# A change to a kernel

A Trainium2 kernel in raw Bass. Each change is traced through the code before it is run; then its result is given, and at the end why.

## The inputs

From the reference program:

~~~python
D_MODEL = 1024
BATCH = 1
SEQ = 512
DEPTH = 1
MIX_W = 1024
CONV_K = 3
CONV_GROUPS = 8
N_HEADS = 16
HEAD_DIM = 64
N_KV = 4
HPG = N_HEADS // N_KV
KV_W = N_KV * HEAD_DIM
L_CMP = 32
STRIDE_CMP = 16
CMP_HIDDEN = 128
L_SEL = 64
N_SEL_BLOCKS = 16
WINDOW = 512
Q_BLOCK = 16
CHUNK = 128
GM_GROUPS = 8
GM_GW = MIX_W // GM_GROUPS
N_BRANCH = 3
EPS = 1e-6
NEG = -1e30
A_OFF = 0
A_COLS = 4 * MIX_W
B_OFF = A_OFF + A_COLS
B_COLS = 2 * MIX_W + 6 * KV_W + 3 * N_HEADS
C_OFF = B_OFF + B_COLS
C_COLS = 3 * MIX_W
G_OFF = C_OFF + C_COLS
G_COLS = N_BRANCH * D_MODEL
IN_COLS = G_OFF + G_COLS
_first_inputs = first_inputs
_narrow_inputs = first_inputs
N_META = 16
BLOCK_Q = 128
SB_HEADS = 4
SP_HEADS = 4
IDX_HEADS = 8
IDX_DIM = 32
TOPK_MAX = 256
DF_HEADS = 4
N_BUCKETS = 32
MAX_DISTANCE = 128
N_BIAS_HEADS = SP_HEADS + DF_HEADS
D_FF = 2816
CONV_WIDTH = 3
NEG_INF = -1e30
SB_W = SB_HEADS * HEAD_DIM
SP_W = SP_HEADS * HEAD_DIM
DF_W = DF_HEADS * 2 * HEAD_DIM
D_IN = sum(SPLITS)
def setup_inputs(seed=0):
    out = dict(first_inputs(seed))
    for name, value in second_inputs(seed + 1).items():
        if name != "x":
            out[name + "_2"] = value
    for name, value in third_inputs(seed + 2).items():
        if name != "x":
            out[name + "_3"] = value
    return out
def setup_inputs(seed=0):
    import zlib
    import numpy as np
    out = dict(_drawn_inputs(seed))
    spreads = {}
    factors = {'lam_k1_2': 4.607,
     'norm_mix_g_3': 2.684,
     'fox_q_norm_g_3': 2.842,
     'fox_k_norm_g_3': 10.315,
     'conv_norm_g_3': 4.849,
     'conv_norm_b_3': 12.338,
     'norm_ffn_g_3': 3.605,
     'ffn_dw_b_3': 2.993}
    for name, (base, spread) in spreads.items():
        noise = np.random.default_rng([zlib.crc32(name.encode()), seed]).standard_normal(out[name].shape)
        drawn = base * np.exp(spread * noise) if base else spread * noise
        out[name] = __import__('jax').numpy.asarray(drawn.astype(out[name].dtype))
    for name, factor in factors.items():
        out[name] = (out[name] * factor).astype(out[name].dtype)
    return out
~~~

## The kernel

This version passes the check below. Parts that the changes do not touch are left out, as marked.

~~~python
import math
from contextlib import ExitStack, contextmanager
import numpy as np
import concourse.bass as bass
from concourse import mybir
F32 = mybir.dt.float32
F32R = mybir.dt.float32r
ALU = mybir.AluOpType
ACT = mybir.ActivationFunctionType
AX_X = mybir.AxisListType.X
P = 128
D = 1024
KT = D // P
S = 512
# ... lines 15 to 26 left out
FFT = D_FF // P
# ... lines 28 to 36 left out
    def __init__(self, eng, done, base=0):
        self.eng, self.done, self.base, self.n = eng, done, base, 0
    def link(self, ins):
        self.n += 1
        ins.then_inc(self.done, 1)
        self.eng.wait_ge(self.done, self.base + self.n)
# ... lines 43 to 51 left out
    def __init__(self, hi, lo):
        self.hi, self.lo = hi, lo
    def tile(self, t, T, rows=P):
        return self.hi[0:rows, t, 0:T], self.lo[0:rows, t, 0:T]
class WeightStream:
    def __init__(self, nc, ctx, stream):
        self.stream, self.total = stream, stream.shape[0]
        self.raw = ctx.enter_context(nc.sbuf_tensor("weights_raw", [P, RAW, KT * P], F32))
        self.hi = ctx.enter_context(nc.sbuf_tensor("weights_hi", [P, CUT, KT * P], F32R))
        self.lo = ctx.enter_context(nc.sbuf_tensor("weights_lo", [P, CUT, KT * P], F32R))
        self.raw_in = [nc.alloc_semaphore(f"weights_raw_in{i}") for i in range(RAW)]
        self.hi_done = nc.alloc_semaphore("weights_hi_done")
        self.lo_done = nc.alloc_semaphore("weights_lo_done")
        self.used = nc.alloc_semaphore("weights_used")
        self.next = 0
    def take(self, n):
        first, self.next = self.next, self.next + n
        return first
    def load(self, sp, first, c):
        at = first + c
# ... lines 72 to 78 left out
        at = first + c
# ... lines 80 to 86 left out
        at = first + c
# ... lines 88 to 104 left out
def phase(nc, run=None):
# ... lines 106 to 110 left out
        def sbuf(name, shape, dtype=F32):
            return ctx.enter_context(nc.sbuf_tensor(f"{name}_{nc.next_id()}", shape, dtype))
        def psum(name, shape):
            return ctx.enter_context(nc.psum_tensor(f"{name}_{nc.next_id()}", shape, F32))
# ... lines 115 to 120 left out
    def __init__(self, nc, block, sems):
        self.block, self.sems = block, sems
        self.arrived = nc.alloc_semaphore(f"arrived_{nc.next_id()}")
        self.sems.append(self.arrived)
        self.edges, self.dense = 0, None
# ... lines 126 to 130 left out
    def lanes(self, order, lanes, lead=0):
        dense = lanes[0] if isinstance(lanes[0], Dense) else None
# ... lines 133 to 166 left out
        self.dense = dense
# ... lines 168 to 175 left out
    slots, fetches = 0, False
# ... lines 177 to 188 left out
    for lane, (weights, begin, end) in enumerate(spans):
        at, total = 0.0, sum(weights)
# ... lines 191 to 224 left out
    def __init__(self, at, opens, closes, ks, products, act=None, dve=None, store=None, act_after=0, dve_after=0):
        self.at, self.opens, self.closes, self.ks, self.products = at, opens, closes, ks, products
        self.act, self.dve, self.store, self.act_after, self.dve_after = act, dve, store, act_after, dve_after
class Dense(Lane):
    def __init__(self, sem, psum, ws, units, chunks, banks=2, abreast=1, acc=None):
        self.ws, self.units, self.banks, self.abreast = ws, units, banks, abreast
        self.first = ws.take(chunks)
        self.products_done = sem("products_done")
        self.taken = [sem(f"taken{i}") for i in range(banks)]
        self.acc = psum("acc", [P, banks, 512]) if acc is None else acc
        self.slots = sum(unit.ks for unit in units) + 1
# ... lines 236 to 297 left out
        at = sorted((k + (behind if u == self.abreast - 1 else 0), u, k) for u, unit in enumerate(early) for k in range(unit.ks))
# ... lines 299 to 350 left out
def feature_units(ws, at, source, n, w, act=None, dve=None, store=None, ready=None, act_after=0, dve_after=0):
# ... lines 352 to 365 left out
def token_units(ws, at, source, tok, act, ready=None):
# ... lines 367 to 384 left out
    def __init__(self, sem, sbuf, psum, k, A, heads, dim, n, w, rows=P, gains=None):
        self.k, self.A, self.heads, self.dim, self.n, self.w, self.rows, self.gains = k, A, heads, dim, n, w, rows, gains
# ... lines 387 to 395 left out
        self.scale = sbuf("scale", [self.groups, n * w])
        self.sums = psum("sums", [P, n, 512])
        self.wide = psum("wide", [P, n, 512])
        self.slots = 2 * len(heads) + 4
# ... lines 400 to 463 left out
    def __init__(self, q, keys, table, values, gate=None, extra=None, penalty=None):
        self.q, self.keys, self.table, self.values = q, keys, table, values
        self.gate, self.extra, self.penalty = gate, extra, penalty
        self.nq, self.nk = q.shape[1], keys.shape[1]
        self.blocks = [(c, min(P, self.nk - c)) for c in range(0, self.nk, P)]
class PairAttend(Lane):
    ITEMS, TURN, WEIGH = 4, 3, 4
    def __init__(self, sem, sbuf, psum, k, groups, wide, longest, tables=None, score_sets=1):
# ... lines 472 to 499 left out
        self.slots = N + self.WEIGH + 1
# ... lines 501 to 658 left out
def spliced(slots, marks):
    order, done = [], 0
    for mark in marks:
        order += [0] * (min(mark, slots) - done) + [1]
        done = min(mark, slots)
    return order + [0] * (slots - done)
class Norm(Lane):
    def __init__(self, sem, sbuf, k, A, source, T, n, w, ready, sums, wide, scale, cut=None, held=None, total=None):
        self.k, self.A, self.source, self.T, self.n, self.w, self.ready = k, A, source, T, n, w, ready
        self.sums, self.wide, self.scale, self.cut = sums, wide, scale, cut
# ... lines 669 to 671 left out
        self.hi_done, self.lo_even, self.lo_odd = sem("hi_done"), sem("lo_even"), sem("lo_odd")
# ... lines 673 to 677 left out
        self.slots = KT + 2
# ... lines 679 to 684 left out
    def act(self, act):
        for t in range(KT):
# ... lines 687 to 692 left out
            if self.cut is not None:
                gain, halves = self.cut
                act.activation(halves.hi[:, t, 0:self.T], self.source(t), ACT.Copy, scale=gain(t)).then_inc(self.hi_done, 1)
            yield
        yield
# ... lines 698 to 703 stand in the diff
        return eng.scalar_tensor_tensor(halves.lo[:, t, 0:self.T], self.source(t), gain(t), halves.hi[:, t, 0:self.T].bitcast(F32),
                                        ALU.mult, ALU.subtract)
    def pe(self, pe):
        G, quarter = self.k.select.shape[1] // 2, self.quarter
        first = 0 if self.total is None else KT - 2
# ... lines 709 to 730 left out
    def dve(self, dve):
        for t in range(KT):
            if self.cut is not None:
                self.rest(dve, t).then_inc(self.lo_even if t % 2 == 0 else self.lo_odd, 1)
# ... lines 735 to 748 left out
class Scaled(Lane):
    def __init__(self, sem, sbuf, source, gain, scale, halves, T):
        self.source, self.gain, self.scale, self.halves, self.T = source, gain, scale, halves, T
        self.scaled, self.hi_done, self.lo_even, self.lo_odd = sem("scaled"), sem("hi_done"), sem("lo_even"), sem("lo_odd")
        self.lo_first = sem("lo_first")
        self.full = sbuf("full", [P, 4, T])
        self.slots = KT + 1
        self.weights = [1] * self.slots
# ... lines 757 to 790 left out
    def __init__(self, sem, source, gain, scale, scale_ready, out):
        self.source, self.gain, self.scale, self.scale_ready, self.out = source, gain, scale, scale_ready, out
        self.scaled, self.even, self.odd = sem("scaled"), sem("even"), sem("odd")
        self.slots = KT
        self.weights = [1] * self.slots
# ... lines 796 to 812 left out
class Down(Lane):
    def __init__(self, sem, up, ws, source, out):
        self.up, self.ws, self.source, self.out = up, ws, source, out
        self.per = -(-FFT // KT)
        self.first = ws.take(KT * self.per)
        self.added = sem("added")
        self.acc = up.value_acc
        self.slots = KT * self.per + 1
        self.weights = [1] * self.slots
# ... lines 822 to 826 left out
        for i, c, at in self.chunks():
# ... lines 828 to 831 left out
        for i, c, at in self.chunks():
# ... lines 833 to 836 left out
        for i, c, at in self.chunks():
# ... lines 838 to 840 left out
    def pe(self, pe):
        for i, c, at in self.chunks():
# ... lines 843 to 845 left out
            elif c == 0:
                self.up.wait_bank(pe, i)
            for j in range(c * KT, min((c + 1) * KT, FFT)):
                if i == 0:
                    self.up.ready(pe, j)
                block = slice(j % KT * P, (j % KT + 1) * P)
# ... lines 852 to 860 left out
        for i, c, at in self.chunks():
# ... lines 862 to 867 left out
    return lambda t: buffer[:, t, offset:offset + n * w]
def tile_at(buffer, i, n, w, offset=0):
# ... lines 870 to 885 stand in the diff
    def wait_bank(self, pe, u):
        pe.wait_ge(self.step_done, FFT - self.U + u + 1)
    def ready(self, pe, j):
# ... lines 889 to 900 stand in the diff
                               ).then_inc(self.rest_done, 1)
            yield
    def pe(self, pe):
        for i in range(FFT):
# ... lines 905 to 913 stand in the diff
                        block = slice(t * P, (t + 1) * P)
                        h_hi, h_lo = self.h(t)
                        last = three_products(pe, acc, (self.ws.hi[:, slot, block], self.ws.lo[:, slot, block]), (h_hi[:, cols], h_lo[:, cols]),
                                              t == 0, t == KT - 1)
                last.then_inc(self.ws.used, 1)
# ... lines 919 to 925 stand in the diff
            yield
    def dve(self, dve):
        T, n, w, ahead = self.T, self.n, self.w, self.ahead
        chain = Chain(dve, self.link)
        chain.link(dve.memset(self.gate_pad[:, :, 0:2], 0.0))
        for i in range(FFT):
            u = i % self.U
# ... lines 933 to 939 stand in the diff
            dve.scalar_tensor_tensor(conv, pad[:, ahead + 2:ahead + 2 + S], taps[2], conv, ALU.mult, ALU.add).then_inc(self.conv_done, 1)
            dve.wait_ge(self.ws.used, self.first + 2 * i + 2)
            if i >= self.U:
                dve.wait_ge(self.rest_done, i - self.U + 1)
            chain.link(dve.tensor_tensor(full, self.value_acc[:, u], self.factor[:, ahead:], ALU.mult))
            dve.wait_ge(self.silu_done, i + 1)
# ... lines 946 to 961 stand in the diff
                run.lanes([0] * up.slots + [1 + lane for lane in order], [up, down, norm])
def halves_of(nc, ctx, name, tiles, T):
    return Halves(*(ctx.enter_context(nc.sbuf_tensor(f"{name}_{part}_{nc.next_id()}", [P, tiles, T], F32R)) for part in ("hi", "lo")))
class Opening(Lane):
    RING = 8
    def __init__(self, sem, sbuf, psum, k, A, ws, b, const, out, w):
        self.k, self.A, self.ws, self.b, self.const, self.out, self.w = k, A, ws, b, const, out, w
# ... lines 969 to 973 left out
        self.inverted, self.spread, self.scaled, self.hi_done = sem("inverted"), sem("spread"), sem("scaled"), sem("hi_done")
# ... lines 975 to 980 left out
        self.scale = sbuf("scale", [4, 2, w // 4])
        self.to_rows = sbuf("to_rows", [4, 4 * P])
        self.sums = psum("sums", [4, 512])
        self.wide = psum("wide", [P, 512])
        self.slots = 2 * KT + 4
# ... lines 986 to 988 left out
    def tile(self, i):
        return (i + KT) % (2 * KT) if i < 2 * KT else i
# ... lines 991 to 1125 left out
    def __init__(self, sem, opening):
        self.opening, self.gate_done = opening, sem("gate_done")
        self.slots = KT + 2
        self.weights = [1] * self.slots
# ... lines 1130 to 1146 left out
    def __init__(self, sem, tiles, ready):
        self.tiles, self.wait, self.done = tiles, ready, sem("done")
        self.slots = len(tiles)
        self.weights = [1] * self.slots
# ... lines 1151 to 1159 left out
    link = sem("link")
    xin, z, conv = sbuf("xin", [P, 2, S]), sbuf("z", [P, 2, S]), sbuf("conv", [P, S])
    pad = sbuf("pad", [P, 2, 2 + S])
# ... lines 1163 to 1199 left out
        self.A, self.kv, self.k_cmp, self.v_cmp = A, kv, k_cmp, v_cmp
# ... lines 1201 to 1206 left out
        self.hidden = sbuf("hidden", [P, 2, NKV * N_CMP])
        self.acc = psum("acc", [P, 2, 512])
        self.pos_acc = psum("pos_acc", [P, 512])
        self.out = psum("out", [P, 2, 512])
        self.slots = 16
# ... lines 1212 to 1268 left out
    slots, weights, fetches = 2, [1, 1], True
    def __init__(self, sem, k, A, distance, distance_cmp, gates, build, ready):
        self.k, self.A, self.distance, self.distance_cmp, self.gates, self.build, self.ready = k, A, distance, distance_cmp, gates, build, ready
        self.loaded, self.hidden, self.built = sem("loaded"), sem("hidden"), sem("built")
# ... lines 1273 to 1283 left out
        first = self.gates[:, 0, 0:3 * NH:3]
# ... lines 1285 to 1287 left out
    def __init__(self, sem, o, z, out):
        self.o, self.z, self.out = o, z, out
        self.opened, self.full_done, self.hi_done, self.lo_even, self.lo_odd = (
            sem("opened"), sem("full_done"), sem("hi_done"), sem("lo_even"), sem("lo_odd"))
        self.slots = KT + 2
        self.weights = [1] * self.slots
# ... lines 1294 to 1332 left out
    units = feature_units(ws, at, h, 1, S, act=open_gate(0)) + feature_units(ws, at + 1, h, 1, S, act=open_gate(1))
# ... lines 1334 to 1370 left out
        gates = sbuf("gates", [P, S // P, 3 * NH])
# ... lines 1372 to 1389 left out
        def take(p):
            if p < 2:
                return lambda act, t, rows, acc: act.activation(v_tok[0:rows, t, p * 2 * P:(p + 1) * 2 * P], acc, ACT.Copy)
            return lambda act, t, rows, acc: act.activation(gates[0:rows, t, :], acc[:, 0:3 * NH], ACT.Sigmoid)
# ... lines 1394 to 1424 left out
def gated_output(nc, run, ws, h, o, z, merged):
    with nc.sbuf_tensor(f"y_hi_{nc.next_id()}", [P, KT, S], F32R) as hi, nc.sbuf_tensor(f"y_lo_{nc.next_id()}", [P, KT, S], F32R) as lo:
        out = Halves(hi, lo)
        with phase(nc, run) as (sem, sbuf, psum):
            gate, link = sbuf("gate", [P, 2, S]), sem("link")
# ... lines 1430 to 1436 left out
        self.A, self.v_tok, self.ready, self.chunks = A, v_tok, ready, S // P
        self.loaded, self.masked, self.var_ready, self.root_done = sem("loaded"), sem("masked"), sem("var_ready"), sem("root_done")
        self.link, self.normed, self.mixed_ready, self.done = sem("link"), sem("normed"), sem("mixed_ready"), sem("done")
# ... lines 1440 to 1445 left out
        self.acc = psum("acc", [P, 2, self.chunks, P])
        self.slots = 1 + 2 * self.chunks + KT + 1
# ... lines 1448 to 1470 left out
        chain = Chain(dve, self.link)
# ... lines 1472 to 1505 left out
    def __init__(self, sem, tiles, factor, ready):
        self.tiles, self.factor, self.ready = tiles, factor, ready
        self.done = sem("done")
        self.slots = KT
        self.weights = [1] * self.slots
# ... lines 1511 to 1534 left out
        units = [unit for p in range(pairs) for unit in token_units(ws, 2 * p, h, S, values(p))]
# ... lines 1536 to 1538 left out
        dense = Dense(sem, psum, ws, units, 2 * pairs + 2 * KT)
        dense.weights = [0.5] * (values_of * KT) + [1] * (dense.slots - values_of * KT)
# ... lines 1541 to 1610 left out
class Stick(Lane):
# ... lines 1612 to 1704 left out
    def pool(self, pool):
        for _ in range(len(self.of_unit[0]) + 1):
            yield
        for u in range(self.U):
            half = self.units[u][1]
            blocks, first = self.kbs[half], self.steps_to[u]
            for j, n in enumerate(self.cum_of[half]):
# ... lines 1712 to 1722 left out
                else:
                    pool.wait_ge(self.cum_done, self.cums_to[u] + j)
                    ins = pool.tensor_tensor(total, self.cum[:, n % 2, :], self.soft[:, blocks[n], :], ALU.add)
# ... lines 1726 to 1831 left out
class TopKeys(Lane):
# ... lines 1833 to 1896 left out
    def dve(self, dve):
        chains = [Chain(dve, link) for link in self.links]
        yield
        for number, blocks in enumerate(self.pairs):
# ... lines 1901 to 1903 left out
            for i in self.jobs_of(blocks):
# ... lines 1905 to 1914 left out
                else:
                    dve.wait_ge(self.added, i)
                    ins = dve.scalar_tensor_tensor(s, self.relu[0:r, i % 2, 0:e - c], weight, s, ALU.mult, ALU.add)
# ... lines 1918 to 2027 left out
    def __init__(self, sem, sbuf, gates, first, n, w, ring=2, tiles=None):
        self.gates, self.first, self.n, self.w, self.ring = gates, first, n, w, ring
        self.stored = [sem(f"stored{i}") for i in range(ring)]
        self.tiles = sbuf("gate_tiles", [P, ring, n * w]) if tiles is None else tiles
        self.chunks = 0
    def units(self, ws, at, h):
        c, ring = self.chunks, self.ring
        self.chunks += 1
        def act(act, half, acc):
            if half == 0 and c >= ring:
                act.wait_ge(self.stored[c % ring], 16 * (c // ring))
            return act.activation(self.tiles[:, c % ring, half * self.w:(half + 1) * self.w], acc, ACT.Copy)
        def store(sp):
            sp.dma_start(self.gates[self.first + c], self.tiles[:, c % ring, :]).then_inc(self.stored[c % ring], 16)
        return feature_units(ws, at, h, self.n, self.w, act=act, store=store)
# ... lines 2043 to 2048 left out
    def __init__(self, store):
        self.store = store
        self.slots, self.weights = 1, [1]
# ... lines 2052 to 2055 left out
    def __init__(self, sem, tiles, pool_every=3):
        self.tiles, self.pool_every = tiles, pool_every
        self.hi_done, self.lo_dve, self.lo_pool = sem("hi_done"), sem("lo_dve"), sem("lo_pool")
        self.slots = len(tiles) + 1
        self.weights = [1] * self.slots
# ... lines 2061 to 2203 left out
def second_attention(nc, run, k, A, ws, halves, x, gain, scale, qm, subln, scratch, h_out, gates):
    n, w = N2, W2
    h = lambda t: halves.tile(t, T2)
    with ExitStack() as ctx:
# ... lines 2208 to 2215 left out
        def tile(dest, i):
            return lambda act, half, acc: act.activation(dest[:, i, half * w:(half + 1) * w], acc, ACT.Copy)
# ... lines 2218 to 2270 left out
        with phase(nc, run) as (sem, sbuf, psum):
            store = GateStore(sem, sbuf, gates, GATES_A, N2, W_OUT)
            units = [unit for c in range(GATES_B) for unit in store.units(ws, c, h_out)]
            dense = Dense(sem, psum, ws, units, GATES_B)
            attention = PairAttend(sem, sbuf, psum, k, groups, True, T2)
            run.lanes(paced((dense.weights, 0, 1), (attention.weights, 0, 1), ([1], 1, 1)), [dense, attention, StoredGates(store)], 2 * KT)
GATES_A, GATES_B, GATES_C = 6, 14, 3
def second_block(nc, k, A, ws, b, scratch):
    n, w = N2, W2
    x = tiles_of(b.x, n, w)
    norm, gate = k.at("attn_norm"), k.at("b_gate")
    ffn = k.at("ffn_norm")
    with run_of(nc) as run, ExitStack() as ctx:
        halves = halves_of(nc, ctx, "h", KT, T2)
        h_out = lambda t: (halves.hi[:, t, OUT:T2], halves.lo[:, t, OUT:T2])
        gates = scratch["gates"][:, :, 0:T_OUT]
        inner = ctx.enter_context(ExitStack())
        qm = inner.enter_context(nc.sbuf_tensor(f"qm_{nc.next_id()}", [P, QM2, T2], F32))
        small = inner.enter_context(nc.sbuf_tensor(f"subln_{nc.next_id()}", [P, 1], F32))
        second_attention(nc, run, k, A, ws, halves, x, lambda t: k.vec[:, norm + t:norm + t + 1], b.scale[:, :], qm, small[:, 0:1], scratch, h_out, gates)
        cuts = halves_of(nc, inner, "y", KT, T_OUT)
        queries = tiles_of(qm, n, w)
        with phase(nc, run) as (sem, sbuf, psum):
            store = GateStore(sem, sbuf, gates, GATES_A + GATES_B, N2, W_OUT)
            units = [unit for c in range(GATES_C) for unit in store.units(ws, c, h_out)]
            dense = Dense(sem, psum, ws, units, GATES_C)
            scaled = HeadNorm(sem, sbuf, psum, k, A, [(queries(DF_Q + head), small[:, 0:1]) for head in range(4)], P, n, w)
            cut = Cut(sem, [(qm[:, t, OUT:], *cuts.tile(t, T_OUT), (lambda act, t=t: act.wait_ge(scaled.done, t - DF_Q + 1)) if t >= DF_Q else None) for t in range(KT)])
# ... lines 2299 to 2307 stand in the diff
                if t == 0:
                    first.wait_free(pe)
                pe.wait_ge(merged.lo_done, t + 1)
            def add(i):
                def into(dve, half, acc):
                    part = b.x[:, i, OUT + half * W_OUT:OUT + (half + 1) * W_OUT]
                    return dve.tensor_tensor(part, part, acc, ALU.add)
                return into
            def tile_done(act, t):
# ... lines 2317 to 2333 stand in the diff
    at = np.concatenate([[0], np.cumsum(widths)])
    part = lambda i: w[:, at[i]:at[i + 1]]
# ... lines 2336 to 2351 left out
CONV_TILES = 2
GATES_D, GATES_E, GATES_F = 12, 4, 7
class Conv(Lane):
    def __init__(self, sem, sbuf, k, source, gate, out, ready, pace):
        self.k, self.source, self.gate, self.out, self.ready, self.pace = k, source, gate, out, ready, pace
        self.back = CONV_W - 1
        self.padded, self.conv_done = sem("padded"), sem("conv_done")
        self.pad = sbuf("pad", [P, CONV_TILES, self.back + S])
        self.slots = 1 + CONV_W
        self.weights = [1] * self.slots
    def dve(self, dve):
        dve.memset(self.pad[:, :, 0:self.back], 0.0).then_inc(self.padded, 1)
        self.ready(dve)
        for t in range(CONV_TILES):
            dve.tensor_tensor(self.pad[:, t, self.back:self.back + S], self.source[:, t, :], self.gate[:, t, :], ALU.mult).then_inc(self.padded, 1)
        dve.wait_ge(self.padded, 1 + CONV_TILES)
        yield
        for i in range(CONV_W):
            self.pace(dve, i)
            for t in range(CONV_TILES):
                piece = CONV_TILES * i + t
                conv, tap = self.out[:, t, :], self.k.one("dw_w", piece)
                if i == 0:
                    dve.tensor_scalar(conv, self.pad[:, t, 0:S], tap, self.k.one("dw_b", t), ALU.mult, ALU.add).then_inc(self.conv_done, 1)
                else:
                    dve.wait_ge(self.conv_done, piece - CONV_TILES + 1)
                    dve.scalar_tensor_tensor(conv, self.pad[:, t, i:i + S], tap, conv, ALU.mult, ALU.add).then_inc(self.conv_done, 1)
            yield
class Decays(Lane):
    fetches = True
    def __init__(self, sem, sbuf, A, hf, sums, ready):
        self.A, self.hf, self.sums, self.ready = A, hf, sums, ready
        self.loaded, self.link, self.log_done = sem("loaded"), sem("link"), sem("log_done")
        self.logs_done, self.key_done, self.summed = sem("logs_done"), sem("key_done"), sem("summed")
        self.resets = sbuf("resets", [P, S])
        self.slots = 5 + HG
        self.weights = [1] * self.slots
# ... lines 2389 to 2578 left out
        def take(head, l):
            n = head * (NL + 1) + 1 + l
            dve.wait_ge(self.pairs_ready, n + 1)
            dve.copy_predicated(self.pairs[:, head % 2], self.masks[:, l + 1:l + 2, :].to_broadcast([P, TILES3, P]),
                                self.pair_acc[:, n % 2]).then_inc(self.pairs_taken, 1)
            dve.wait_ge(self.pairs_taken, n + 1)
# ... lines 2585 to 2622 left out
    def __init__(self, sem, sbuf, psum, k, conv):
        self.k, self.conv = k, conv
        self.summed, self.centred, self.squared, self.var_ready = sem("summed"), sem("centred"), sem("squared"), sem("var_ready")
        self.root_done, self.inverted, self.scaled, self.done = sem("root_done"), sem("inverted"), sem("scaled"), sem("done")
        self.square = sbuf("square", [P, CONV_TILES, S])
        self.scale = sbuf("scale", [P, 2, S])
        self.acc = psum("acc", [P, 2, S])
        self.slots = 8
        self.weights = [1] * self.slots
# ... lines 2632 to 2683 left out
    def __init__(self, sem, sbuf, k, A, ff, sums, rows, gain):
        self.k, self.A, self.ff, self.sums, self.rows, self.gain = k, A, ff, sums, rows, gain
        self.loaded, self.ones_done, self.scaled, self.minus_done = sem("loaded"), sem("ones_done"), sem("scaled"), sem("minus_done")
        self.link, self.log_done, self.soft_done, self.done = sem("link"), sem("log_done"), sem("soft_done"), sem("done")
        self.a = sbuf("a", [P, 2, S])
        self.ones = sbuf("ones", [P, S])
        self.slots = 5
        self.weights = [1] * self.slots
# ... lines 2692 to 2723 left out
    def __init__(self, sem, heads, gates, ready):
        self.heads, self.gates, self.ready = heads, gates, ready
        self.gated = sem("gated")
        self.slots = HG
        self.weights = [1] * self.slots
# ... lines 2729 to 2734 left out
class PackedMerge(Lane):
# ... lines 2736 to 2818 left out
    def dve(self, dve):
        chain = Chain(dve, self.combined)
        def combine(i):
# ... lines 2822 to 2828 left out
            chain.add(dve.tensor_tensor(terms[0], terms[0], sums[0], ALU.mult))
            chain.add(dve.tensor_tensor(sums[1], terms[1], sums[1], ALU.mult))
            chain.add(dve.tensor_tensor(sums[2], terms[2], sums[2], ALU.mult))
            chain.after()
            chain.link(dve.tensor_tensor(terms[0], terms[0], sums[1], ALU.add))
# ... lines 2834 to 2836 left out
        for i, j, b in self.blocks():
            if j == 2 and i >= 1:
                combine(i - 1)
# ... lines 2840 to 2846 stand in the diff
    h = lambda t: halves.tile(t, S)
    with ExitStack() as ctx:
        def keep(name, shape, where=ctx):
            return where.enter_context(nc.sbuf_tensor(f"{name}_{nc.next_id()}", shape, F32))
# ... lines 2851 to 2856 left out
        def tile(dest, i):
            return lambda act, half, acc: act.activation(dest[:, i, :], acc, ACT.Copy)
# ... lines 2859 to 2862 left out
        with ExitStack() as inner:
            hf = keep("hf", [P, HG, S], inner)
            sums = keep("sums", [P, HG, S], inner)
            with phase(nc, run) as (sem, sbuf, psum):
                value, gate = sbuf("value", [P, CONV_TILES, S]), sbuf("gate", [P, CONV_TILES, S])
                scaled = Scaled(sem, sbuf, x, lambda t: k.vec[:, mix + t:mix + t + 1], b.scale[:, 0:S], halves, S)
# ... lines 2869 to 2874 left out
                dense = Dense(sem, psum, ws, units, 18 + FOX_TILES, abreast=2)
# ... lines 2876 to 2881 left out
                convolved = Conv(sem, sbuf, k, value, gate, conv, gate_ready, lambda dve, i: dense.wait_unit(dve, 3 + i * (len(units) - 5) // CONV_W))
                decays = Decays(sem, sbuf, A, hf, sums, forget_ready)
                order = paced((dense.weights, 0, 1), (convolved.weights, 0.16, 1), (decays.weights, 0.3, 0.8))
                run.lanes([3] * scaled.slots + order, [dense, convolved, decays, scaled])
            with phase(nc, run) as (sem, sbuf, psum):
                store = GateStore(sem, sbuf, gates, 0, 1, S)
                units = [unit for c in range(GATES_D) for unit in store.units(ws, c, h)]
                dense = Dense(sem, psum, ws, units, GATES_D)
# ... lines 2890 to 2892 left out
        with phase(nc, run) as (sem, sbuf, psum):
            silu = sbuf("silu", [P, HG, S])
            store = GateStore(sem, sbuf, gates, GATES_D, 1, S)
            units = features(0, HG, lambda i: lambda act, half, acc: act.activation(silu[:, i, :], acc, ACT.Silu))
            units += [unit for c in range(GATES_E) for unit in store.units(ws, HG + c, h)]
            dense = Dense(sem, psum, ws, units, HG + GATES_E)
# ... lines 2899 to 2920 left out
        cuts = halves_of(nc, ctx, "y", spans[-1][1], S)
        with phase(nc, run) as (sem, sbuf, psum):
            store = GateStore(sem, sbuf, gates, GATES_D + GATES_E, 1, S)
            units = [unit for c in range(GATES_F) for unit in store.units(ws, c, h)]
            dense = Dense(sem, psum, ws, units, GATES_F)
# ... lines 2926 to 2928 left out
                      + [(fox[:, FQ + pair, :], *cuts.tile(pair, S), lambda act, pair=pair: act.wait_ge(attention.out_read, len(groups) - pairs + pair + 1)) for pair in range(pairs)])
            order = paced((dense.weights, 0, 1), (attention.weights, 0, 1), ([1] * (HG + CONV_TILES), 0.2, 0.8), ([1], 1, 1))
# ... lines 2931 to 2939 stand in the diff
                if t == 0:
                    first.wait_free(pe)
                pe.wait_ge(merged.lo_done, t + 1)
            def add(i):
                def into(dve, half, acc):
                    part = b.x[:, i, META:META + S]
# ... lines 2946 to 2965 stand in the diff
    at = np.concatenate([[0], np.cumsum(widths)])
    part = lambda i: w[:, at[i]:at[i + 1]]
    A["level_masks"] = level_masks()
    wb, gates = v["w_branch_3"][0], tiled(part(10))
# ... lines 2970 to 2978 left out
    tiles += [gates[0:GATES_D], tiled(part(7), HG_V), gates[GATES_D:]]
# ... lines 2980 to 2982 left out
class Consts:
    def __init__(self, vec, places):
        self.vec, self.places = vec, places
    def at(self, name):
        return self.places[name][0]
# ... lines 2988 to 2993 left out
class Buffers:
    def __init__(self, x, scale):
        self.x, self.scale = x, scale
def build(nc, A, out, vec_places, const_places, scratch):
    with ExitStack() as ctx:
        def sbuf(name, shape):
            return ctx.enter_context(nc.sbuf_tensor(name, shape, F32))
# ... lines 3001 to 3153 left out
def kernel(**inputs):
# ... lines 3155 to 3160 left out
    scratch = {"bias_rows": nc.dram_tensor("bias_rows", (8, TAB + P - 1), F32, kind="Internal").ap(),
               "gates": nc.dram_tensor("gates", (3 * KT, P, T2), F32, kind="Internal").ap()}
# ... lines 3163 to 3165 left out
~~~

## The check

Each version is built for the chip and then run in the instruction-level simulator with its race detector on. The run must end, and the outputs must be finite and agree with the reference within bounds. A version can fail by a data race, a semaphore race, a deadlock, NaN or inf, wrong values, a read of memory that it has not written, or a refusal by the build. The simulator fills memory that was never written with NaN and refuses most reads of bytes that still belong to an earlier tile.

## Change 1, to the kernel above

~~~diff
--- before.py
+++ after.py
@@ -698,6 +698,8 @@
         act.wait_ge(self.mean_done, 1)
         act.activation(self.root[:, 1], self.root[:, 0], ACT.Sqrt).then_inc(self.root_done, 1)
         yield
+    def ready_unscaled(self, eng, t):
+        eng.wait_ge(self.lo_even if t % 2 == 0 else self.lo_odd, t // 2 + 1)
     def rest(self, eng, t):
         gain, halves = self.cut
         eng.wait_ge(self.hi_done, t + 1)
@@ -870,16 +872,16 @@
     return buffer[:, bass.ds(i, 1), offset:offset + n * w].rearrange("p a (n w) -> p (a n) w", n=n)
 class Up(Lane):
     U = 2
-    def __init__(self, sem, sbuf, psum, k, ws, h, n, w, conv_w, conv_b, factor, hidden):
+    def __init__(self, sem, sbuf, psum, k, ws, h, n, w, conv_w, conv_b, factor, hidden, lead):
         self.k, self.ws, self.h, self.n, self.w, self.conv_w, self.conv_b = k, ws, h, n, w, conv_w, conv_b
         self.factor, self.hidden, self.T, self.ahead = factor, hidden, n * w, n * w - S
-        self.first = ws.take(2 * FFT)
+        self.first = ws.take(2 * FFT - 1) - 1
         self.link, self.conv_done, self.silu_done = sem("link"), sem("conv_done"), sem("silu_done")
         self.step_done, self.rest_done = sem("step_done"), sem("rest_done")
         self.gate_pad = sbuf("gate_pad", [P, self.U, 2 + self.T])
         self.conv = sbuf("conv", [P, self.U, S])
         self.full = sbuf("full", [P, self.U, S])
-        self.gate_acc = psum("gate_acc", [P, self.U, n, 512])
+        self.gate_acc = [lead[:, 0:n, :], lead[:, 1:2, :] if n == 1 else psum("gate_acc", [P, n, 512])]
         self.value_acc = psum("value_acc", [P, self.U, 512])
         self.slots = FFT
         self.weights = [1] * self.slots
@@ -889,12 +891,12 @@
         pe.wait_ge(self.rest_done, j + 1)
     def sp(self, sp):
         for i in range(FFT):
-            for c in (2 * i, 2 * i + 1):
+            for c in (2 * i, 2 * i + 1)[i == 0:]:
                 self.ws.load(sp, self.first, c + AHEAD + RAW)
             yield
     def pool(self, pool):
         for i in range(FFT):
-            for c in (2 * i, 2 * i + 1):
+            for c in (2 * i, 2 * i + 1)[i == 0:]:
                 self.ws.rest(pool, self.first, c + AHEAD)
             pool.wait_ge(self.step_done, i + 1)
             pool.tensor_tensor(self.hidden.lo[:, i, :], self.full[:, i % self.U], self.hidden.hi[:, i, :].bitcast(F32), ALU.subtract
@@ -905,9 +907,9 @@
             u = i % self.U
             if i >= self.U:
                 pe.wait_ge(self.step_done, i - self.U + 1)
-            gate = [(self.gate_acc[:, u, piece, 0:self.w], slice(piece * self.w, (piece + 1) * self.w)) for piece in range(self.n)]
+            gate = [(self.gate_acc[u][:, piece, 0:self.w], slice(piece * self.w, (piece + 1) * self.w)) for piece in range(self.n)]
             value = [(self.value_acc[:, u], slice(self.ahead, self.T))]
-            for j, sums in enumerate((gate, value)):
+            for j, sums in [(0, gate), (1, value)][i == 0:]:
                 slot = self.ws.ready(pe, self.first, 2 * i + j)
                 for acc, cols in sums:
                     for t in range(KT):
@@ -919,7 +921,7 @@
             yield
     def act(self, act):
         for i in range(FFT):
-            for c in (2 * i, 2 * i + 1):
+            for c in (2 * i, 2 * i + 1)[i == 0:]:
                 self.ws.round(act, self.first, c + AHEAD)
             act.wait_ge(self.conv_done, i + 1)
             act.activation(self.conv[:, i % self.U, :], self.conv[:, i % self.U, :], ACT.Silu).then_inc(self.silu_done, 1)
@@ -933,7 +935,7 @@
             pad, conv, full = self.gate_pad[:, u], self.conv[:, u, :], self.full[:, u, :]
             taps = [self.k.vec[:, self.conv_w + FFT * tap + i:self.conv_w + FFT * tap + i + 1] for tap in range(3)]
             dve.wait_ge(self.ws.used, self.first + 2 * i + 1)
-            chain.link(dve.tensor_tensor(pad[:, 2:2 + T].rearrange("p (n w) -> p n w", n=n), self.gate_acc[:, u, :, 0:w],
+            chain.link(dve.tensor_tensor(pad[:, 2:2 + T].rearrange("p (n w) -> p n w", n=n), self.gate_acc[u][:, :, 0:w],
                                          self.factor.rearrange("p (n w) -> p n w", n=n), ALU.mult))
             chain.link(dve.tensor_scalar(conv, pad[:, ahead:ahead + S], taps[0], self.k.vec[:, self.conv_b + i:self.conv_b + i + 1], ALU.mult, ALU.add))
             chain.link(dve.scalar_tensor_tensor(conv, pad[:, ahead + 1:ahead + 1 + S], taps[1], conv, ALU.mult, ALU.add))
@@ -946,16 +948,16 @@
             chain.link(dve.tensor_tensor(full, conv, full, ALU.mult))
             dve.tensor_copy(self.hidden.hi[:, i, :], full).then_inc(self.step_done, 1)
             yield
-def feed_forward(nc, run, k, A, ws, conv_w, conv_b, h, x, n, w, scale, next_norm=None):
+def feed_forward(nc, run, k, A, ws, conv_w, conv_b, h, x, n, w, scale, lead, next_norm=None):
     with ExitStack() as ctx:
         hidden = halves_of(nc, ctx, "hidden", FFT, S)
         with phase(nc, run) as (sem, sbuf, psum):
-            up = Up(sem, sbuf, psum, k, ws, h, n, w, conv_w, conv_b, scale, hidden)
+            up = Up(sem, sbuf, psum, k, ws, h, n, w, conv_w, conv_b, scale, hidden, lead)
             down = Down(sem, up, ws, lambda t: hidden.tile(t, S), x)
             if next_norm is None:
                 run.lanes([0] * up.slots + [1] * down.slots, [up, down])
             else:
-                norm = Norm(sem, sbuf, k, A, x, S, 1, S, down.ready, up.gate_acc[:, 0, 0, :], up.gate_acc[:, 1, 0:1, :], next_norm,
+                norm = Norm(sem, sbuf, k, A, x, S, 1, S, down.ready, up.gate_acc[0][:, 0, :], up.gate_acc[1][:, 0:1, :], next_norm,
                             held=(up.conv[:, :, 0:S], up.gate_pad[0:4, 0, 0:S // 2].rearrange("p (a b) -> p a b", a=2), up.gate_pad[0:4, 1, 0:4 * P],
                                   lambda sp: sp.wait_ge(up.step_done, FFT)), total=up.full[:, 0, :])
                 order = spliced(down.slots, [(t + 1) * down.per + 1 for t in range(KT)] + [down.slots] * 2)
@@ -2299,9 +2301,10 @@
             run.lanes(paced((dense.weights, 0, 1), (scaled.weights, 0, 0.8), (cut.weights, 0, 1), ([1], 1, 1)),
                       [dense, scaled, cut, StoredGates(store)], 2 * KT)
         out = halves_of(nc, inner, "merged", KT, T_OUT)
+        lead = ctx.enter_context(nc.psum_tensor(f"lead_{nc.next_id()}", [P, 2, 512], F32))
         with phase(nc, run) as (sem, sbuf, psum):
             store = GateStore(sem, sbuf, gates, GATES_A + GATES_B + GATES_C, N2, W_OUT, ring=1)
-            first = Dense(sem, psum, ws, store.units(ws, 0, h_out), 1)
+            first = Dense(sem, psum, ws, store.units(ws, 0, h_out), 1, acc=lead)
             merged = Merge(sem, sbuf, psum, k, ws, gates.rearrange("(b i) p t -> i p b t", b=3), gate, lambda t: cuts.tile(t, T_OUT),
                            [(SB_Q, SP_Q), (SP_Q, DF_Q), (DF_Q, KT)], out, N2, W_OUT, store)
             def ready(pe, t):
@@ -2317,17 +2320,19 @@
                 dense.wait_unit(act, n * t)
                 dense.wait_unit(act, n * t + 1)
             units = [unit for i in range(KT) for unit in feature_units(ws, i, lambda t: out.tile(t, T_OUT), N2, W_OUT, dve=add(i), ready=ready if i == 0 else None)]
-            dense = Dense(sem, psum, ws, units, KT, abreast=2, acc=first.acc)
+            units += feature_units(ws, KT, lambda t: halves.tile(t, T_OUT), N2, W_OUT, ready=lambda pe, t: scaled.ready_unscaled(pe, t))
+            dense = Dense(sem, psum, ws, units, KT + 1, abreast=2, acc=lead)
             scaled = Norm(sem, sbuf, k, A, tiles_of(b.x, N2, W_OUT, OUT), T_OUT, N2, W_OUT, tile_done, merged.acc[:, 0, 0, :], merged.acc[:, 0, 1:3, :],
                           b.scale[:, 0:T_OUT],
                           cut=(lambda t: k.vec[:, ffn + t:ffn + t + 1], halves),
                           held=(merged.gate[:, 0, 0:2, :], merged.gate[0:4, 1, 0, 0:T_OUT // 2].rearrange("p (a b) -> p a b", a=2),
                                 merged.gate[0:4, 2, 0, 0:4 * P], lambda sp: sp.wait_ge(merged.full_done, n * KT)), total=merged.gate[:, 0, 2, :])
-            order = spliced(dense.slots, [n * (t + 1) * KT + 5 for t in range(KT)] + [dense.slots] * 2)
+            end = N2 * KT * KT + 4
+            order = spliced(dense.slots, [N2 * (t + 1) * KT + 5 for t in range(KT - 1)] + [end, end, end + 2 * N2 + 1])
             run.lanes([0] * first.slots + [1] * merged.slots + [2 + lane for lane in order], [first, merged, dense, scaled], 2 * KT)
         inner.close()
         feed_forward(nc, run, k, A, ws, k.at("conv_w_2"), k.at("conv_b_2"), lambda t: halves.tile(t, T_OUT), tiles_of(b.x, 1, S, META), N2, W_OUT,
-                     b.scale[:, 0:T_OUT], next_norm=b.scale[:, 0:S])
+                     b.scale[:, 0:T_OUT], lead, next_norm=b.scale[:, 0:S])
 def lay_out_second(v, A):
     w = v["w_in_2"][0]
     widths = [256] * 6 + [256, 32, 8, 512, 512, 512, D, D, D]
@@ -2840,7 +2845,7 @@
             yield
         combine(KT - 1)
         yield
-def third_mixer(nc, run, k, A, ws, b, x, halves, gates):
+def third_mixer(nc, run, block, k, A, ws, b, x, halves, gates):
     mix, ffn = k.at("norm_mix_3"), k.at("norm_ffn_3")
     pairs = FOX // 2
     spans = [(0, pairs), (pairs, pairs + HG), (pairs + HG, pairs + HG + CONV_TILES)]
@@ -2931,9 +2936,10 @@
             order = [2 if lane == 2 else lane for lane in order]
             run.lanes(order, [dense, attention, cut, StoredGates(store)], 2 * KT)
         out = halves_of(nc, ctx, "out", KT, S)
+        lead = block.enter_context(nc.psum_tensor(f"lead_{nc.next_id()}", [P, 2, 512], F32))
         with phase(nc, run) as (sem, sbuf, psum):
             store = GateStore(sem, sbuf, gates, GATES_D + GATES_E + GATES_F, 1, S, ring=1, tiles=view(11 * S, 1, S))
-            first = Dense(sem, psum, ws, store.units(ws, 0, h), 1)
+            first = Dense(sem, psum, ws, store.units(ws, 0, h), 1, acc=lead)
             merged = PackedMerge(sem, psum, k, ws, gates.rearrange("(b i) p t -> i p b t", b=3), k.at("gate_b_3"),
                                  lambda j: cuts.tile(j, S, HG_V if spans[1][0] <= j < spans[1][1] else P), spans, ring, full, out, S, store)
             def ready(pe, t):
@@ -2946,20 +2952,23 @@
                     return dve.tensor_tensor(part, part, acc, ALU.add)
                 return into
             units = [unit for i in range(KT) for unit in feature_units(ws, i, lambda t: out.tile(t, S), 1, S, dve=add(i), ready=ready if i == 0 else None)]
-            dense = Dense(sem, psum, ws, units, KT, abreast=2, acc=first.acc)
+            units += feature_units(ws, KT, h, 1, S, ready=lambda pe, t: scaled.ready_unscaled(pe, t))
+            dense = Dense(sem, psum, ws, units, KT + 1, abreast=2, acc=lead)
             scaled = Norm(sem, sbuf, k, A, x, S, 1, S, dense.wait_unit, merged.acc[:, 0, 0, :], merged.acc[:, 0, 1:2, :], b.scale[:, 0:S],
                           cut=(lambda t: k.vec[:, ffn + t:ffn + t + 1], halves),
                           held=(merged.gate[:, 0, 0:2, :], merged.gate[0:4, 1, 0, 0:S // 2].rearrange("p (a b) -> p a b", a=2),
                                 merged.gate[0:4, 2, 0, 0:4 * P], lambda sp: sp.wait_ge(merged.full_done, KT)), total=merged.gate[:, 0, 2, :])
-            order = spliced(dense.slots, [(t + 1) * KT + 5 for t in range(KT)] + [dense.slots] * 2)
+            end = KT * KT + 4
+            order = spliced(dense.slots, [(t + 1) * KT + 5 for t in range(KT - 1)] + [end, end, end + 3])
             run.lanes([0] * first.slots + [1] * merged.slots + [2 + lane for lane in order], [first, merged, dense, scaled], KT)
+    return lead
 def third_block(nc, k, A, ws, b, scratch):
     n, w = 1, S
     x = tiles_of(b.x, n, w, META)
     with run_of(nc) as run, ExitStack() as ctx:
         halves = halves_of(nc, ctx, "h", KT, S)
-        third_mixer(nc, run, k, A, ws, b, x, halves, scratch["gates"][:, :, 0:S])
-        feed_forward(nc, run, k, A, ws, k.at("ffn_dw_w"), k.at("ffn_dw_b"), lambda t: halves.tile(t, S), x, n, w, b.scale[:, 0:S])
+        lead = third_mixer(nc, run, ctx, k, A, ws, b, x, halves, scratch["gates"][:, :, 0:S])
+        feed_forward(nc, run, k, A, ws, k.at("ffn_dw_w"), k.at("ffn_dw_b"), lambda t: halves.tile(t, S), x, n, w, b.scale[:, 0:S], lead)
 def lay_out_third(v, A):
     w = v["w_in_3"][0]
     widths = [FOX * HD] * 3 + [FOX, 512, 512, HG * HG_V, HG * HG_V, 256, 256, 3 * D]
~~~

### Trace

1. The hunks in order.
- `Norm.ready_unscaled`: new wait on `lo_even`/`lo_odd` for tile t.
- `Up.__init__`: takes `2*FFT-1` chunks, `first` shifted by -1; `gate_acc` becomes a list built on PSUM `lead`.
- `Up.sp`, `pool`, `act`: chunk 0 skipped at i = 0.
- `Up.pe`: gate group skipped at i = 0; new indexing.
- `Up.dve`: reads `gate_acc[u]`.
- `feed_forward`: `lead` argument; next Norm gets `gate_acc[0][:, 0, :]` and `gate_acc[1][:, 0:1, :]`.
- `second_block`: `lead` [P, 2, 512] entered on `ctx`; both Dense lanes use it; extra units for chunk KT with no `act` or `dve`; `KT + 1` chunks; new marks.
- `third_mixer`, `third_block`: the same, `lead` entered on `block` and returned.

2. Chunk count. FFT = 2816/128 = 22. With `ws.next` = N before `dense`, the old code gave dense N..N+7 and `Up.first` = N+8. Now dense takes N..N+8, `take(43)` returns N+9, and `first` = N+8. Up ends at N+52, as before (N+8+44). Chunk `first+0`, the gate weights of step 0, is dense's chunk KT. The layout of the stream is unchanged.

3. Pipeline work per chunk. `(2 * i, 2 * i + 1)[i == 0:]` gives (1,) at i = 0, (2, 3) at i = 1, (42, 43) at i = 21. The skipped load, round and rest carry the offsets of chunk 0 and now belong to dense's ninth chunk. The Dense lines that issue them are left out. By count, 9 + 43 = 8 + 44, so no chunk is dropped or doubled.

4. `ws.used`. DVE at i = 0 has `dve.wait_ge(self.ws.used, self.first + 2 * i + 1)`, value N+9: nine dense chunks used. At i = 0 Up's PE makes one increment (N+10), which meets the wait `first + 2`. At i = 1 the waits are N+11 and N+12, and at i = 21 N+51 and N+52. These match one increment per chunk. The N+9 increment belongs to the closing unit of chunk KT, so it orders the gate matmuls before the DVE read; that increment's line is left out.

5. Which bank holds the lead result? `self.taken` has one semaphore per bank with banks = 2; the bank choice itself is left out. With alternation by unit, block two has 16 earlier units, so units 16 and 17 land in banks 0 and 1, matching `lead[:, 0:2, :]` read as pieces 0 and 1. Block three has 8 earlier units, so unit 8 lands in bank 0, matching `lead[:, 0:1, :]`. Both parities agree with alternation.

6. Reuse of `lead` in Up, n = 1. `gate_acc[1]` is `lead[:, 1:2, :]`, written by PE at i = 1 with no `step_done` wait since i < U. Its last reader was DVE's `add(7)` of unit 7. Is PE ordered after it? Unit 8's matmuls wait through `ready_unscaled` on `lo_odd` >= 4 for tile 7. That increment comes from `rest(dve, 7)`, which waits `hi_done` >= 8, the ACT copy of x tile 7, itself behind `dense.wait_unit` for unit 7. Completion of `add(7)` therefore precedes PE's later matmuls. At i = 2 PE waits `step_done` >= 1 before overwriting bank 0, after DVE's linked read at i = 0. With n = 2, u = 1 has its own fresh `gate_acc`, and `lead` is rewritten only at i = 2 under the same wait.

7. The new wait values. `self.rest(dve, t).then_inc(self.lo_even if t % 2 == 0 else self.lo_odd, 1)`: t = 0 needs even >= 1, t = 1 odd >= 1, t = 4 even >= 3, t = 7 odd >= 4. Each semaphore has one incrementing engine in the printed lines. `lo` done implies `hi` done through the `hi_done` wait. The lambda names `scaled` late, and it is bound before `run.lanes`. The lead units read `halves`, which hold gain times x without the scale, and `Up.dve` multiplies by `factor` afterwards as before.

8. Lane order, block two. `dense.slots` = 18·8 + 1 = 145. Marks are 21, 37, ..., 117, then 132, 132, 137: ten marks for `KT + 2` Norm slots. Unit 15's last product is dense slot 127; its evacuation follows within the few slots that the old "+5" allowed. Norm slot 7 now comes after 132 dense slots, one earlier than the old mark 133, which was clamped to 129 with everything issued. Lead products occupy slots 128 to 143. Slots 128..131 need tiles 0..3 at most, whose `rest` was issued at marks 21..69. Tile 7 is first needed at slot 135 or later, after mark 132. PE's Norm work at marks 132, 132 and 137 does not depend on later lead products. A cycle would need `add(7)` of unit 15 to be issued on DVE after slot 132; the lag is in the left-out Dense lines.

9. Block three. Slots = 9·8 + 1 = 73, marks 13..61, then 68, 68, 71. Unit 8 uses slots 64..71, tile 7 at slot 71, after mark 68. The last Norm slot precedes that product and depends only on Norm's own chain.

10. Units with neither `act` nor `dve`. Both default to None in `feature_units`; how Dense handles an unevacuated unit is left out. Nothing printed waits on `taken` after them.

11. PSUM space. The Trainium skill, "PSUM — Partial Sum Buffer", gives 8 banks of 2 KiB per partition. In the merge phases `lead` replaces `first.acc`, two banks for two. Block two's feed-forward: `lead` 2, `gate_acc` 2, `value_acc` 2 = 6, equal to the old 4 + 2. Block three: 2 + 2 = 4, as before. The next Norm uses `lead` bank 0 and `gate_acc` bank 0, two distinct banks as earlier; its waits are unchanged in the printed lines.

12. Lifetimes. In block two `lead` enters `ctx` after `inner`, so it survives `inner.close()` and is freed when `ctx` exits. `inner` holds only SBUF tensors. In block three `lead` enters the outer stack while `third_mixer`'s `ctx` holds SBUF tensors by the printed lines, and these close before it. Among printed PSUM tensors the release order stays nested. Whether the builder demands nesting across both memories, the Trainium skill does not say.

13. Operands. DVE reads one PSUM input and one SBUF `factor`; shapes are [P, n, w] on both sides. Matmul outputs stay within one bank each. `three_products` opens each group with `t == 0`, so stale written-bits are cleared per bank. `Down` still uses `value_acc` only.

14. Weighing. No printed line gives a certain fault. Possible ones, in order met: a build failure on unevacuated units or interleaved release, a deadlock at mark 132 or 68 if the evacuation lags, a race across the phase edge. The riskiest new access is PE's write of `lead[:, 1:2, :]` at i = 1 in block three, closed by `eng.wait_ge(self.lo_even if t % 2 == 0 else self.lo_odd, t // 2 + 1)` for tile 7; the cross-phase read of `lead` is closed by `dve.wait_ge(self.ws.used, self.first + 2 * i + 1)`. The forecast is a pass.

Verdict before the run: it passes the check (chance of passing: 66 in 100).

### Result

The version passed the check. It also gave the right result on a Trainium2 chip.

## Why change 1 passed

A near version read memory that it had not written, or went out of bounds:

~~~text
RuntimeError: Attempt to read data for psum tensor gate_acc_17968 (id: 40) accessed memory that's potentially conflicting with
  - acc_16480 (line 114, 
~~~

From that version to this one (the hunks that bear on the fault; 7 others are left out):

~~~diff
--- before.py
+++ after.py
@@ -882,5 +882,5 @@
         self.conv = sbuf("conv", [P, self.U, S])
         self.full = sbuf("full", [P, self.U, S])
-        self.gate_acc = psum("gate_acc", [P, self.U, n, 512])
+        self.gate_acc = [lead[:, 0:n, :], lead[:, 1:2, :] if n == 1 else psum("gate_acc", [P, n, 512])]
         self.value_acc = psum("value_acc", [P, self.U, 512])
         self.slots = FFT
@@ -908,5 +908,5 @@
             if i >= self.U:
                 pe.wait_ge(self.step_done, i - self.U + 1)
-            gate = [(self.gate_acc[:, u, piece, 0:self.w], slice(piece * self.w, (piece + 1) * self.w)) for piece in range(self.n)]
+            gate = [(self.gate_acc[u][:, piece, 0:self.w], slice(piece * self.w, (piece + 1) * self.w)) for piece in range(self.n)]
             value = [(self.value_acc[:, u], slice(self.ahead, self.T))]
             for j, sums in [(0, gate), (1, value)][i == 0:]:
@@ -936,5 +936,5 @@
             taps = [self.k.vec[:, self.conv_w + FFT * tap + i:self.conv_w + FFT * tap + i + 1] for tap in range(3)]
             dve.wait_ge(self.ws.used, self.first + 2 * i + 1)
-            chain.link(dve.tensor_tensor(pad[:, 2:2 + T].rearrange("p (n w) -> p n w", n=n), self.gate_acc[:, u, :, 0:w],
+            chain.link(dve.tensor_tensor(pad[:, 2:2 + T].rearrange("p (n w) -> p n w", n=n), self.gate_acc[u][:, :, 0:w],
                                          self.factor.rearrange("p (n w) -> p n w", n=n), ALU.mult))
             chain.link(dve.tensor_scalar(conv, pad[:, ahead:ahead + S], taps[0], self.k.vec[:, self.conv_b + i:self.conv_b + i + 1], ALU.mult, ALU.add))
@@ -2302,7 +2302,8 @@
                       [dense, scaled, cut, StoredGates(store)], 2 * KT)
         out = halves_of(nc, inner, "merged", KT, T_OUT)
+        lead = ctx.enter_context(nc.psum_tensor(f"lead_{nc.next_id()}", [P, 2, 512], F32))
         with phase(nc, run) as (sem, sbuf, psum):
             store = GateStore(sem, sbuf, gates, GATES_A + GATES_B + GATES_C, N2, W_OUT, ring=1)
-            first = Dense(sem, psum, ws, store.units(ws, 0, h_out), 1)
+            first = Dense(sem, psum, ws, store.units(ws, 0, h_out), 1, acc=lead)
             merged = Merge(sem, sbuf, psum, k, ws, gates.rearrange("(b i) p t -> i p b t", b=3), gate, lambda t: cuts.tile(t, T_OUT),
                            [(SB_Q, SP_Q), (SP_Q, DF_Q), (DF_Q, KT)], out, N2, W_OUT, store)
@@ -2321,5 +2322,5 @@
             units = [unit for i in range(KT) for unit in feature_units(ws, i, lambda t: out.tile(t, T_OUT), N2, W_OUT, dve=add(i), ready=ready if i == 0 else None)]
             units += feature_units(ws, KT, lambda t: halves.tile(t, T_OUT), N2, W_OUT, ready=lambda pe, t: scaled.ready_unscaled(pe, t))
-            dense = Dense(sem, psum, ws, units, KT + 1, abreast=2, acc=first.acc)
+            dense = Dense(sem, psum, ws, units, KT + 1, abreast=2, acc=lead)
             scaled = Norm(sem, sbuf, k, A, tiles_of(b.x, N2, W_OUT, OUT), T_OUT, N2, W_OUT, tile_done, merged.acc[:, 0, 0, :], merged.acc[:, 0, 1:3, :],
                           b.scale[:, 0:T_OUT],
@@ -2332,5 +2333,5 @@
         inner.close()
         feed_forward(nc, run, k, A, ws, k.at("conv_w_2"), k.at("conv_b_2"), lambda t: halves.tile(t, T_OUT), tiles_of(b.x, 1, S, META), N2, W_OUT,
-                     b.scale[:, 0:T_OUT], next_norm=b.scale[:, 0:S])
+                     b.scale[:, 0:T_OUT], lead, next_norm=b.scale[:, 0:S])
 def lay_out_second(v, A):
     w = v["w_in_2"][0]
~~~

The most fragile place is step i = 0 of `Up`. `[(0, gate), (1, value)][i == 0:]` skips the gate matmuls, so DVE reads sums that PE wrote one phase earlier, as dense's chunk KT.

The rule comes from the checker and its message: most reads must go through the tensor that last wrote those bytes. Three lines satisfy it. `lead = ctx.enter_context(nc.psum_tensor(...))` lives outside the phase, `acc=lead` makes dense write into it, and `self.gate_acc = [lead[:, 0:n, :], ...]` makes `self.gate_acc[u][:, :, 0:w]` read the same tensor at u = 0. `dve.wait_ge(self.ws.used, self.first + 2 * i + 1)` orders that read behind the matmuls.

The near version kept `psum("gate_acc", [P, self.U, n, 512])`, a fresh tensor, while dense wrote `first.acc`, allocated inside the phase. Nothing wrote `gate_acc[:, 0]` before DVE read it at i = 0. The message matches: a read of `gate_acc_17968` met bytes of `acc_16480`, likely `first.acc` of the second block; the message names neither lane nor block. In the kernel before the change, the same allocation was safe because PE wrote the gate group at i = 0 itself. No chip run of the near version is shown; on a chip it could be right only if both tensors got the same banks.

The trace in hindsight. Steps 5 and 12 decided it: dense's last units land in the banks of `lead` that `Up` reads, and `lead` outlives the phase. Step 14 ranked the PE write at i = 1 as riskiest, while the near run failed on the cross-phase read, named second. Steps 3, 4, 5, 6, 8, 9 and 10 rested on left-out lines: bank alternation, `ks` = KT, N2 = 2, the evacuation lag, the `wait_unit` call in `Norm.act`. The pass settles the doubts on unevacuated units, release order, and deadlock at marks 132 and 68.

To carry over. When a change moves a matmul group into an earlier phase and leaves its reader behind, check that writer and reader use one PSUM tensor allocated outside both phases, with matching bank indices, and that a semaphore wait still orders the read.
